# Group loop re-interleaved: one shared scan schedule, weight prefetch before normalisation, norm matmuls inside the second z projection, later low-part subtract

A Trainium2 kernel in Tile, reviewed for correctness before it was run.

## The reference

~~~python
import jax, jax.numpy as jnp
from jax import lax
import numpy as np
D_MODEL = 1024
BATCH = 1
SEQ = 512
DEPTH = 1
N_META = 16
POOL_WIDTH = D_MODEL
POOL_GROUPS = 4
POOL_GROUP_DIM = POOL_WIDTH // POOL_GROUPS
POOL_WINDOWS = (2, 4, 8, 16)
SSM_EXPAND = 2
D_INNER = SSM_EXPAND * D_MODEL
SSM_HEAD_DIM = 64
SSM_HEADS = D_INNER // SSM_HEAD_DIM
SSM_GROUPS = 8
HEADS_PER_GROUP = SSM_HEADS // SSM_GROUPS
D_STATE = 128
CONV_WIDTH = 4
CHUNK = 128
D_XBC = D_INNER + 2 * SSM_GROUPS * D_STATE
D_FF = 4 * D_MODEL
N_BRANCHES = 2
EPS = 1e-5
OFF_POOL = 0
OFF_Z = OFF_POOL + POOL_WIDTH
OFF_XBC = OFF_Z + D_INNER
OFF_DT = OFF_XBC + D_XBC
OFF_GATE = OFF_DT + SSM_HEADS
IN_COLS = OFF_GATE + N_BRANCHES * D_MODEL
kernel_name = "hybrid_pool_ssd_gated_parallel"
def rmsnorm(x, w):
    xf = x.astype(jnp.float32)
    xf = xf * lax.rsqrt(jnp.mean(xf * xf, axis=-1, keepdims=True) + EPS)
    return xf.astype(x.dtype) * w
def pool_mixer(u, w_group, scale):
    bsz, seqlen, _ = u.shape
    ug = u.reshape(bsz, seqlen, POOL_GROUPS, POOL_GROUP_DIM)
    pos = jnp.arange(seqlen)[None, :, None]
    outs = []
    for g, win in enumerate(POOL_WINDOWS):
        xg = ug[:, :, g, :]
        cs = jnp.cumsum(xg.astype(jnp.float32), axis=1)
        shifted = jnp.pad(cs, ((0, 0), (win, 0), (0, 0)))[:, :seqlen]
        count = jnp.minimum(pos + 1, win).astype(jnp.float32)
        mean = (cs - shifted) / count
        outs.append(mean.astype(u.dtype) - xg)
    pooled = jnp.stack(outs, axis=2)
    y = jnp.einsum("blgc,gcd->blgd", pooled, w_group).reshape(bsz, seqlen, POOL_WIDTH)
    return y * scale
def causal_depthwise_conv(x, w, b):
    seqlen = x.shape[1]
    xp = jnp.pad(x, ((0, 0), (CONV_WIDTH - 1, 0), (0, 0)))
    y = b
    for k in range(CONV_WIDTH):
        y = y + xp[:, k:k + seqlen] * w[k]
    return y
def ssd_chunked(x, dt, a, b_mat, c_mat):
    bsz, seqlen = x.shape[0], x.shape[1]
    pad = (-N_META) % CHUNK
    lp = seqlen + pad
    nc = lp // CHUNK
    def fpad(t):
        return jnp.pad(t, [(0, 0), (pad, 0)] + [(0, 0)] * (t.ndim - 2))
    xf = fpad(x).astype(jnp.float32)
    dtf = fpad(dt).astype(jnp.float32)
    bf = fpad(b_mat).astype(jnp.float32).reshape(bsz, nc, CHUNK, SSM_GROUPS, D_STATE)
    cf = fpad(c_mat).astype(jnp.float32).reshape(bsz, nc, CHUNK, SSM_GROUPS, D_STATE)
    xdt = (xf * dtf[..., None]).reshape(bsz, nc, CHUNK, SSM_GROUPS, HEADS_PER_GROUP, SSM_HEAD_DIM)
    a_dt = (dtf * a.astype(jnp.float32)).reshape(bsz, nc, CHUNK, SSM_GROUPS, HEADS_PER_GROUP)
    a_cs = jnp.cumsum(a_dt, axis=2)
    mask = jnp.tril(jnp.ones((CHUNK, CHUNK), dtype=bool))[:, :, None, None]
    diff = a_cs[:, :, :, None] - a_cs[:, :, None, :]
    lmat = jnp.exp(jnp.where(mask, diff, -jnp.inf))
    cb = jnp.einsum("bclgn,bcsgn->bclsg", cf, bf)
    y_diag = jnp.einsum("bclsg,bclsgr,bcsgrp->bclgrp", cb, lmat, xdt)
    decay_states = jnp.exp(a_cs[:, :, -1:] - a_cs)
    states = jnp.einsum("bclgn,bclgr,bclgrp->bcgrpn", bf, decay_states, xdt)
    chunk_decay = jnp.exp(a_cs[:, :, -1])
    def step(h, inp):
        dec, st = inp
        return dec[..., None, None] * h + st, h
    h0 = jnp.zeros((bsz, SSM_GROUPS, HEADS_PER_GROUP, SSM_HEAD_DIM, D_STATE), jnp.float32)
    _, prev = lax.scan(step, h0, (jnp.moveaxis(chunk_decay, 1, 0), jnp.moveaxis(states, 1, 0)))
    prev = jnp.moveaxis(prev, 0, 1)
    y_off = jnp.einsum("bclgn,bcgrpn,bclgr->bclgrp", cf, prev, jnp.exp(a_cs))
    y = (y_diag + y_off).reshape(bsz, lp, SSM_HEADS, SSM_HEAD_DIM)[:, pad:]
    return y.astype(x.dtype)
def mamba2_branch(z, xbc, dt_raw, conv_w, conv_b, dt_bias, a_log, d_skip, norm_w):
    bsz, seqlen, _ = z.shape
    xbc = jax.nn.silu(causal_depthwise_conv(xbc, conv_w, conv_b))
    xs = xbc[..., :D_INNER].reshape(bsz, seqlen, SSM_HEADS, SSM_HEAD_DIM)
    b_mat = xbc[..., D_INNER:D_INNER + SSM_GROUPS * D_STATE].reshape(bsz, seqlen, SSM_GROUPS, D_STATE)
    c_mat = xbc[..., D_INNER + SSM_GROUPS * D_STATE:].reshape(bsz, seqlen, SSM_GROUPS, D_STATE)
    dt = jax.nn.softplus(dt_raw + dt_bias)
    a = -jnp.exp(a_log)
    y = ssd_chunked(xs, dt, a, b_mat, c_mat) + xs * d_skip[:, None]
    y = y.reshape(bsz, seqlen, D_INNER) * jax.nn.silu(z)
    yg = y.reshape(bsz, seqlen, SSM_GROUPS, D_INNER // SSM_GROUPS).astype(jnp.float32)
    yg = yg * lax.rsqrt(jnp.mean(yg * yg, axis=-1, keepdims=True) + EPS)
    return yg.reshape(bsz, seqlen, D_INNER).astype(z.dtype) * norm_w
def setup_inputs(seed: int = 0) -> dict:
    key = jax.random.key(seed)
    ks = jax.random.split(key, 24)
    f32 = jnp.float32
    nrm = lambda k, shape, s: jax.random.normal(k, shape, f32) * s
    dt_init = jnp.exp(jax.random.uniform(ks[9], (DEPTH, SSM_HEADS), f32, np.log(1e-3), np.log(1e-1)))
    return {
        "x": nrm(ks[0], (BATCH, SEQ, D_MODEL), 1.0),
        "meta_tokens": nrm(ks[1], (N_META, D_MODEL), 1.0),
        "mix_norm_w": 1.0 + nrm(ks[2], (DEPTH, D_MODEL), 0.02),
        "w_in": nrm(ks[3], (DEPTH, D_MODEL, IN_COLS), D_MODEL ** -0.5),
        "b_gate": nrm(ks[4], (DEPTH, N_BRANCHES * D_MODEL), 0.02),
        "pool_w_group": nrm(ks[5], (DEPTH, POOL_GROUPS, POOL_GROUP_DIM, POOL_GROUP_DIM), POOL_GROUP_DIM ** -0.5),
        "pool_scale": 1.0 + nrm(ks[6], (DEPTH, POOL_WIDTH), 0.02),
        "w_pool_up": nrm(ks[7], (DEPTH, POOL_WIDTH, D_MODEL), POOL_WIDTH ** -0.5),
        "conv_w": nrm(ks[8], (DEPTH, CONV_WIDTH, D_XBC), CONV_WIDTH ** -0.5),
        "conv_b": nrm(ks[10], (DEPTH, D_XBC), 0.02),
        "dt_bias": dt_init + jnp.log(-jnp.expm1(-dt_init)),
        "a_log": jnp.log(jax.random.uniform(ks[11], (DEPTH, SSM_HEADS), f32, 1.0, 16.0)),
        "d_skip": 1.0 + nrm(ks[12], (DEPTH, SSM_HEADS), 0.02),
        "ssd_norm_w": 1.0 + nrm(ks[13], (DEPTH, D_INNER), 0.02),
        "w_ssd_out": nrm(ks[14], (DEPTH, D_INNER, D_MODEL), D_INNER ** -0.5),
        "w_o": nrm(ks[15], (DEPTH, D_MODEL, D_MODEL), D_MODEL ** -0.5),
        "mlp_norm_w": 1.0 + nrm(ks[16], (DEPTH, D_MODEL), 0.02),
        "w_ff1": nrm(ks[17], (DEPTH, D_MODEL, D_FF), D_MODEL ** -0.5),
        "w_ff2": nrm(ks[18], (DEPTH, D_FF, D_MODEL), 0.5 * D_FF ** -0.5),
        "final_norm_w": 1.0 + nrm(ks[19], (D_MODEL,), 0.02),
    }
def reference(x, meta_tokens, mix_norm_w, w_in, b_gate, pool_w_group, pool_scale, w_pool_up,
              conv_w, conv_b, dt_bias, a_log, d_skip, ssd_norm_w, w_ssd_out, w_o,
              mlp_norm_w, w_ff1, w_ff2, final_norm_w):
    bsz = x.shape[0]
    meta = jnp.broadcast_to(meta_tokens[None].astype(x.dtype), (bsz, N_META, D_MODEL))
    h = jnp.concatenate([meta, x], axis=1)
    for i in range(DEPTH):
        u = rmsnorm(h, mix_norm_w[i])
        proj = u @ w_in[i]
        u_pool = proj[..., OFF_POOL:OFF_Z]
        z = proj[..., OFF_Z:OFF_XBC]
        xbc = proj[..., OFF_XBC:OFF_DT]
        dt_raw = proj[..., OFF_DT:OFF_GATE]
        gates = jax.nn.sigmoid(proj[..., OFF_GATE:] + b_gate[i])
        gate_pool = gates[..., :D_MODEL]
        gate_ssd = gates[..., D_MODEL:]
        y_pool = pool_mixer(u_pool, pool_w_group[i], pool_scale[i]) @ w_pool_up[i]
        y_ssd = mamba2_branch(z, xbc, dt_raw, conv_w[i], conv_b[i], dt_bias[i], a_log[i],
                              d_skip[i], ssd_norm_w[i]) @ w_ssd_out[i]
        h = h + (gate_pool * y_pool + gate_ssd * y_ssd) @ w_o[i]
        v = rmsnorm(h, mlp_norm_w[i])
        hid = jax.nn.relu(v @ w_ff1[i])
        h = h + (hid * hid) @ w_ff2[i]
    out = rmsnorm(h, final_norm_w)
    return out[:, N_META:]
_drawn_inputs = setup_inputs
def setup_inputs(seed=0):
    import zlib
    import numpy as np
    out = dict(_drawn_inputs(seed))
    spreads = {}
    factors = {'mix_norm_w': 3.344,
     'b_gate': 8.0,
     'pool_scale': 6.852,
     'conv_b': 24.968,
     'd_skip': 64.0,
     'ssd_norm_w': 48.392,
     'mlp_norm_w': 16.776,
     'final_norm_w': 8.091}
    for name, (base, spread) in spreads.items():
        noise = np.random.default_rng([zlib.crc32(name.encode()), seed]).standard_normal(out[name].shape)
        drawn = base * np.exp(spread * noise) if base else spread * noise
        out[name] = __import__('jax').numpy.asarray(drawn.astype(out[name].dtype))
    for name, factor in factors.items():
        out[name] = (out[name] * factor).astype(out[name].dtype)
    return out
~~~

## The kernel before

This version passed the check below.

Parts that the change does not touch are left out, as marked.

~~~python
from contextlib import ExitStack
import numpy as np
import concourse.bass as bass
from concourse import mybir
from concourse._compat import with_exitstack
from concourse.masks import make_identity
F32 = mybir.dt.float32
F32R = mybir.dt.float32r
AF = mybir.ActivationFunctionType
ALU = mybir.AluOpType
P = 128
D = 1024
SEQ = 512
NM = 16
L = SEQ + NM
HALF = L // 2
NK = D // P
G = 8
R = 4
HEADS = 32
HEAD = 64
DI = 2048
FF = 4096
EPS = 1e-5
WIN = (2, 4, 8, 16)
OFF_Z = 1024
OFF_XBC = 3072
OFF_DT = 7168
OFF_GATE = 7200
V_MIX, V_BG, V_PS, V_CW, V_CB, V_DS, V_SN, V_MN, V_DTB, V_AL = (
    0, 8, 24, 32, 160, 192, 208, 224, 232, 233)
V_N = 234
GATES_FIRST = 3
GATE_AT = {1: 3, 2: 4, 3: 5, 6: 6}
POOL_ORDER = (3, 2, 1, 0)
MERGE = (0, 4, 1, 5, 2, 6, 3, 7)
WO_ORDER = [(q, i) for q in ("b11", "b12", "b22") for i in range(2)]
WARM = 9
MQ = 80
@with_exitstack
def kernel_body(ctx: ExitStack, tc, xT, x, w, vec, fnw, out):
    nc = tc.nc
    act, dve, pe, pool = nc.scalar, nc.vector, nc.tensor, nc.gpsimd
    const = ctx.enter_context(tc.tile_pool(name="const", bufs=1, side="left"))
    wp = ctx.enter_context(tc.tile_pool(name="wp", bufs=4, side="left"))
    dram = ctx.enter_context(tc.tile_pool(name="dram", bufs=1, space=bass.MemoryType.DRAM))
    psa = ctx.enter_context(tc.tile_pool(name="psa", bufs=2, space=bass.MemoryType.PSUM))
    psb = ctx.enter_context(tc.tile_pool(name="psb", bufs=4, space=bass.MemoryType.PSUM))
    nblk = [0]
    def block_tiles():
        b = nblk[0]
        nblk[0] += 1
        return (b, wp.tile([P, 1024], F32, tag="raw", name=f"raw{b}", bufs=3),
                wp.tile([P, 1024], F32R, tag="whi", name=f"whi{b}"),
                wp.tile([P, 1024], F32R, tag="wlo", name=f"wlo{b}"))
    def block_part(t, c):
        b, raw, hi, lo = t
        nc.sync.dma_start(raw[:, c], w[b, :, c])
        act.copy(hi[:, c], raw[:, c])
        dve.tensor_tensor(lo[:, c], raw[:, c], hi[:, c].bitcast(F32), op=ALU.subtract)
    ahead = []
    depth = [0]
    def block():
        while len(ahead) <= depth[0]:
            ahead.append(block_tiles())
            block_part(ahead[-1], slice(0, 1024))
        return ahead.pop(0)[2:]
    def units():
        while True:
            hi, lo = block()
            for j in range(NK):
                yield hi[:, j * P : (j + 1) * P], lo[:, j * P : (j + 1) * P]
    def mm3(ps, a, b, first, last):
        (ah, al), (bh, bl) = a, b
        pe.matmul(ps, ah, bh, start=first, stop=False)
        pe.matmul(ps, ah, bl, start=False, stop=False)
        pe.matmul(ps, al, bh, start=False, stop=last)
    ident = const.tile([P, P], F32, name="ident")
    make_identity(nc, ident)
    ones_r = const.tile([P, P], F32R, name="ones_r")
    ones_f = const.tile([P, P], F32, name="ones_f")
    dve.memset(ones_f, 1.0)
    dve.tensor_copy(ones_r, ones_f)
    tri = const.tile([P, P], F32, name="tri")
    pool.affine_select(out=tri, in_=ones_f, compare_op=ALU.is_ge, fill=0.0, base=0,
                       pattern=[[1, P]], channel_multiplier=-1)
    sel = const.tile([P, 2, P], F32, name="sel")
    dve.tensor_copy(sel[:, 0, :], ident[:, P - 1 : P].to_broadcast([P, P]))
    dve.tensor_copy(sel[:, 1, :], ident[:, NM - 1 : NM].to_broadcast([P, P]))
    eps = const.tile([P, 1], F32, name="eps")
    dve.memset(eps, EPS)
    vs = const.tile([P, V_N], F32, name="vs")
# ... lines 93 to 95 left out
    dtok = const.tile([P, 2, 4, HEADS], F32, name="dtok")
    dtm = const.tile([NM, 2, HEADS], F32, name="dtm")
    dec = const.tile([P, 4, HEADS], F32, name="dec")
    cdec = const.tile([P, 4, HEADS], F32, name="cdec")
    decm = const.tile([NM, HEADS], F32, name="decm")
    u_stack = ExitStack()
    up = u_stack.enter_context(tc.tile_pool(name="up", bufs=1, side="left"))
    uh = [up.tile([P, 64 + SEQ], F32R, name=f"uh{k}")[:, 64 - NM :] for k in range(NK)]
    ul = [up.tile([P, 64 + SEQ], F32R, name=f"ul{k}")[:, 64 - NM :] for k in range(NK)]
    gc_stack = ExitStack()
    gc = gc_stack.enter_context(tc.tile_pool(name="gc", bufs=2, side="left", reuse_waits="tile"))
    bm = gc.tile([MQ, P], F32R, name="bm", bufs=1)
    xm = gc.tile([MQ, R, HEAD], F32R, name="xm", bufs=1)
    dve.tensor_scalar(bm, ones_f[:MQ], 0.0, None, op0=ALU.mult)
    for i in range(2):
        dve.tensor_scalar(xm[:, 2 * i : 2 * i + 2, :].rearrange("p r d -> p (r d)"), ones_f[:MQ], 0.0, None,
                          op0=ALU.mult)
    m1p = ctx.enter_context(tc.tile_pool(name="m1p", bufs=1, side="right", reuse_waits="tile"))
    m1 = [m1p.tile([P, SEQ], F32, tag=f"m1_{d}", name=f"m1_{d}") for d in range(NK)]
    def psum2(name):
        return psa.tile([P, 1024], F32, tag="mm", name=name)
    def psum1(name):
        return psb.tile([P, 512], F32, tag="s", name=name)
    def proj_step(outs, k, wblk, rhs):
        wh, wl = (t[:, k * P : (k + 1) * P] for t in wblk)
        for o, c in outs:
            pe.matmul(o, wh, rhs[0][k][:, c], start=k == 0, stop=False)
            pe.matmul(o, wh, rhs[1][k][:, c], start=False, stop=False)
        for o, c in outs:
            pe.matmul(o, wl, rhs[0][k][:, c], start=False, stop=k == NK - 1)
    def proj(outs, wblk, rhs):
        for k in range(NK):
            proj_step(outs, k, wblk, rhs)
    def wide(ps, skip=0):
        h = (L - skip) // 2
        runs = [(ps[:, 512 - h : 512], slice(skip, skip + h)),
                (ps[:, 512 : 512 + h], slice(skip + h, L))]
        return runs, ps[:, 512 - h : 512 + h]
    def narrow(ps):
        return [(ps, slice(NM, L))]
    pre_stack = ExitStack()
    pre = pre_stack.enter_context(tc.tile_pool(name="pre", bufs=1, side="right"))
    xt = [pre.tile([P, L], F32, name=f"xt{k}") for k in range(NK)]
    xh = [pre.tile([P, 64 + SEQ], F32R, name=f"xh{k}")[:, 64 - NM :] for k in range(NK)]
    xl = [pre.tile([P, 64 + SEQ], F32R, name=f"xl{k}")[:, 64 - NM :] for k in range(NK)]
    pre.tile([P, 40], F32, name="x_pad")
    rsb = pre.tile([P, L], F32, name="rsb")
    q = pre.tile([P, L], F32, name="q")
    X, U = (xh, xl), (uh, ul)
    H = HEADS
# ... lines 146 to 149 left out
    wdt, wB = block_tiles(), block_tiles()
    b, raw, hi, lo = wdt
    nc.sync.dma_start(raw[:, :256], w[b, :, :256])
    spread = lambda t: t.rearrange("p (k c h) -> p k c h", c=4, h=HEADS)
    once = raw[:, :256].rearrange("p (k h) -> p k h", h=HEADS).unsqueeze(2).to_broadcast([P, NK, 4, HEADS])
    for n in range(WARM):
# ... lines 156 to 159 left out
    def x_split(k):
        act.activation(xh[k], xt[k], AF.Copy, scale=col(V_MIX, k))
        dve.scalar_tensor_tensor(xl[k], xt[k], col(V_MIX, k), xh[k].bitcast(F32),
                                 op0=ALU.mult, op1=ALU.subtract)
    x_load(0)
    act.copy(spread(hi)[:, :2], once[:, :2])
    dve.tensor_tensor(spread(lo)[:, :2], once[:, :2], spread(hi)[:, :2].bitcast(F32), op=ALU.subtract)
    x_split(0)
    block_part(wB, slice(0, 256))
# ... lines 169 to 178 left out
    def square(k):
        if k == 0:
            act.activation(q, xt[k], AF.Square)
        else:
            s = pre.tile([P, L], F32, tag="sq", name=f"sq{k}", bufs=2)
# ... lines 184 to 194 left out
    def col_sums(name, qt, n2, tags, bufs=1):
        qh = n2.tile(list(qt.shape), F32R, tag=tags[0], name=f"qh{name}", bufs=bufs)
        ql = n2.tile(list(qt.shape), F32R, tag=tags[1], name=f"ql{name}", bufs=bufs)
# ... lines 198 to 200 left out
    NT = L // 6
# ... lines 202 to 204 left out
    rs = pre.tile([NT, 6], F32, name="rs")
    rsh = pre.tile([NT, 6], F32R, name="rsh")
    rsl = pre.tile([NT, 6], F32R, name="rsl")
# ... lines 208 to 212 left out
    for t, name in ((rsh, "dgh"), (rsl, "dgl")):
        d = pre.tile([NT, 6, NT], F32R, tag="sq", name=name, bufs=2)
# ... lines 215 to 217 left out
    for i in range(2):
        pb = psum1(f"pb1_{i}")
        c = slice(3 * i, 3 * i + 3)
        for n in range(2):
            pe.matmul(pb[:, : 3 * NT], ones_r[:NT], dg[n][:, c, :].rearrange("p a b -> p (a b)"),
                      start=n == 0, stop=n == 1)
        act.copy(rsb[:, i * HALF : (i + 1) * HALF], pb[:, :HALF])
    dts = ExitStack()
    dp = dts.enter_context(tc.tile_pool(name="dp", bufs=1, side="right"))
    W = P + NM
    def dtile(name):
        return dp.tile([P, W], F32, name=name)
    v, e, s, s2, pl, dt, acs = (dtile(n) for n in ("dv", "de", "ds", "ds2", "dpl", "ddt", "dacs"))
    for c in range(4):
        r = slice(c * H, (c + 1) * H)
        src = pdt[0][r, NM + c * P : NM + (c + 1) * P] if c < 2 else pdt[1][r, (c - 2) * P : (c - 1) * P]
        dve.tensor_tensor(v[r, :P], src, rsb[r, NM + c * P : NM + (c + 1) * P], op=ALU.mult)
    dve.tensor_tensor(v[:, P:], pdt[0][:, :NM], rsb[:, :NM], op=ALU.mult)
    act.activation(e, v, AF.Abs, bias=col(V_DTB, 0))
    act.activation(e, e, AF.Exp, scale=-1.0)
    ea = dp.tile([P, 1], F32, name="ea")
    act.activation(ea, col(V_AL, 0), AF.Exp)
    dve.tensor_scalar(s, e, 2.0, None, op0=ALU.add)
    dve.reciprocal(s, s)
    dve.tensor_tensor(s, s, e, op=ALU.mult)
    dve.tensor_tensor(s2, s, s, op=ALU.mult)
    dve.tensor_scalar(pl, s2, 1.0 / 15, None, op0=ALU.mult)
    for k in range(6, 0, -1):
        dve.scalar_tensor_tensor(pl, pl, 1.0 / (2 * k + 1), s2, op0=ALU.add, op1=ALU.mult)
    dve.scalar_tensor_tensor(pl, pl, 1.0, s, op0=ALU.add, op1=ALU.mult)
    dve.tensor_scalar(v, v, col(V_DTB, 0), 0.0, op0=ALU.add, op1=ALU.max)
    dve.scalar_tensor_tensor(dt, pl, 2.0, v, op0=ALU.mult, op1=ALU.add)
    dve.tensor_scalar(v, dt, ea, -1.0, op0=ALU.mult, op1=ALU.mult)
    for c in (slice(0, P), slice(P, W)):
        n = c.stop - c.start
        dve.tensor_tensor_scan(acs[:, c], ones_f[:, :n], v[:, c], 0.0, op0=ALU.mult, op1=ALU.add)
    acs_d = dram.tile([H, SEQ], F32, name="acs_d")
    for c in range(4):
# ... lines 256 to 265 left out
    pe.matmul(pq[:NM, 128 : 128 + H], sel[:NM, 1, :NM], dtm[:, 1, :], start=True, stop=True)
    fl = lambda t: t.rearrange("p c h -> p (c h)")
    dve.tensor_tensor(fl(dec), pq[:, :128], fl(dtok[:, 1, :, :]), op=ALU.subtract)
    dve.tensor_tensor(decm, pq[:NM, 128 : 128 + H], dtm[:, 1, :], op=ALU.subtract)
    act.activation(fl(dec), fl(dec), AF.Exp)
    act.activation(decm, decm, AF.Exp)
    act.activation(fl(cdec), pq[:, :128], AF.Exp)
    dve.tensor_tensor(decm, dtm[:, 0, :], decm, op=ALU.mult)
    def norm_u():
        for k in range(NK):
            dve.scalar_tensor_tensor(xt[k], xt[k], col(V_MIX, k), rsb, op0=ALU.mult, op1=ALU.mult)
            act.copy(uh[k], xt[k])
            dve.tensor_tensor(ul[k], xt[k], uh[k].bitcast(F32), op=ALU.subtract)
    def conv(dst, src, ct):
        n = dst.shape[-1]
        e = src.shape[-1] - n
        act.activation(dst, src[:, e:], AF.Identity, bias=col(V_CB, ct), scale=col(V_CW, ct * 4 + 3))
        for j in range(1, 4):
            o = max(0, j - e)
            dve.scalar_tensor_tensor(dst[:, o:], src[:, e + o - j : e + n - j],
                                     col(V_CW, ct * 4 + 3 - j), dst[:, o:], op0=ALU.mult, op1=ALU.add)
    def silu(t):
        act.activation(t, t, AF.Silu)
    def group_tiles(g):
        xc = gc.tile([P, 2, L], F32, tag="xc", name=f"xc{g}")
        bt = gc.tile([P, L], F32, tag="bt", name=f"bt{g}")
        ct = gc.tile([P, SEQ], F32, tag="ct", name=f"ct{g}")
        zt = gc.tile([P, 2, SEQ], F32, tag="zt", name=f"zt{g}", bufs=1)
        return xc, bt, ct, zt
    def first_raw(name, ps, skip):
        r = pre.tile([P, L - skip], F32, tag="raw0", name=f"raw0_{name}", bufs=4)
        act.copy(r, ps)
        dve.tensor_tensor(r, r, rsb[:, skip:], op=ALU.mult)
        return r
    def tiles_of(g, cur):
        xc, bt, ct, zt = cur
        return ((bt, 16 + g, 0), (ct, 24 + g, NM - 4), (xc[:, 0, :], 2 * g, 0), (xc[:, 1, :], 2 * g + 1, 0))
    def first_group(cur):
        zt = cur[3]
        for dst, t, skip in tiles_of(0, cur):
            if t == 16:
                view = viewB
            else:
                runs, view = wide(psum2(f"px0_{t}"), skip)
                proj(runs, block(), X)
            conv(dst, first_raw(t, view, skip), t)
            silu(dst)
        ps = psum2("pz0")
        for i in range(2):
            proj(narrow(ps[:, i * SEQ : (i + 1) * SEQ]), block(), X)
        dve.tensor_tensor(zt, ps.rearrange("p (i t) -> p i t", i=2),
                          rsb[:, NM:].unsqueeze(1).to_broadcast([P, 2, SEQ]), op=ALU.mult)
        silu(zt.rearrange("p i t -> p (i t)"))
    def xbc_tile(g, cur, n):
        dst, t, skip = tiles_of(g, cur)[n]
        runs, view = wide(psum2(f"px{g}_{t}"), skip)
        proj(runs, block(), U)
        return lambda: conv(dst, view, t)
    def z_half(ps, i):
        proj(narrow(ps[:, i * SEQ : (i + 1) * SEQ]), block(), U)
    def bc(ap, n):
        return ap.unsqueeze(len(ap.shape)).to_broadcast(list(ap.shape) + [n])
    class Scan:
        def __init__(self, g, cur):
            self.g, self.cur = g, cur
            self.hs = slice(R * g, R * g + R)
            self.abc = gs.tile([P, R, SEQ], F32, tag="abc", name=f"abc{g}")
            nc.gpsimd.dma_start(self.abc, acs_d[self.hs, :].partition_broadcast(P))
            self.dm = self.abc.rearrange("p r (c l) -> p r c l", c=4)
        def turn(self):
            g, hs = self.g, self.hs
            xc, bt, ct, zt = self.cur
            self.xdt = xdt = gs.tile([P, 4, R, 64], F32, tag="xdt", name=f"xdt{g}")
            xdm = gs.tile([NM, R, 64], F32, tag="xdm", name=f"xdm{g}")
            self.btok = gs.tile([P, 3, P], F32, tag="btok", name=f"btok{g}")
            ptb = psum1(f"ptb{g}")
            for c in range(3):
                pe.transpose(ptb[:, c * P : (c + 1) * P], bt[:, tok(c)], ident)
            pe.transpose(ptb[:NM, 3 * P :], bt[:, :NM], ident)
            hi, mid, low = slice(0, NM), slice(32, 32 + NM), slice(64, 64 + NM)
            pbm = ptb[:NM, 3 * P :]
            act.copy(bm[hi], pbm)
            act.copy(bm[mid], pbm)
            act.copy(self.btok.rearrange("p c n -> p (c n)"), ptb[:, : 3 * P])
            dve.tensor_tensor(bm[low], pbm, bm[hi].bitcast(F32), op=ALU.subtract)
            pm = psum1(f"ptm{g}")
            for i in range(2):
                pe.transpose(pm[:NM, i * P : (i + 1) * P], xc[:, i, :NM], ident)
            dve.tensor_tensor(xdm, pm[:NM, :256].rearrange("p (r d) -> p r d", r=R),
                              bc(decm[:, hs], 64), op=ALU.mult)
            dve.tensor_copy(xm[hi], xdm)
            dve.tensor_copy(xm[low], xdm)
            dve.tensor_tensor(xm[mid], xdm, xm[hi].bitcast(F32), op=ALU.subtract)
            for b in range(2):
                pt = psum1(f"ptx{g}_{b}")
                for c in range(2):
                    for i in range(2):
                        o = c * 256 + i * P
                        pe.transpose(pt[:, o : o + P], xc[:, i, tok(2 * b + c)], ident)
                dve.tensor_tensor(xdt[:, 2 * b : 2 * b + 2, :, :],
                                  pt.rearrange("p (c r d) -> p c r d", c=2, r=R),
                                  bc(dtok[:, 0, 2 * b : 2 * b + 2, hs], 64), op=ALU.mult)
            self.xdd = gs.tile([P, 3, R, 64], F32, tag="xdd", name=f"xdd{g}")
            dve.tensor_tensor(self.xdd, xdt[:, :3, :, :], bc(dec[:, :3, hs], 64), op=ALU.mult)
        def spread(self):
            self.eb = gs.tile([P, 2, SEQ], F32, tag="eb", name=f"eb{self.g}")
            ap = self.abc.rearrange("p (i j) l -> p i j l", j=2)
            for j in range(2):
                js = slice(64 * j, 64 * j + 64)
                act.activation(self.eb[js, :, :], ap[js, :, j, :], AF.Exp)
        def spans(self, rs):
            for r in rs:
                for c in range(4):
                    h = R * self.g + r
                    act.activation(self.dm[:, r, c, :], self.dm[:, r, c, :], AF.Relu, scale=-1.0,
                                   bias=dtok[:, 1, c, h : h + 1])
        def decays(self, i):
            d = self.abc[:, 2 * i : 2 * i + 2]
            act.activation(d, d, AF.Exp, scale=-1.0)
        def states(self):
            g, hs, btok, xdd = self.g, self.hs, self.btok, self.xdd
            xc, bt, ct, zt = self.cur
            pc = psum1(f"pcb{g}")
            for c in range(4):
                pe.matmul(pc[:, c * P : (c + 1) * P], bt[:, tok(c)], ct[:, ctok(c)], start=True, stop=True)
            self.cbm = gs.tile([P, 4, P], F32, tag="cbm", name=f"cbm{g}")
            dve.tensor_tensor(self.cbm, pc.rearrange("p (c l) -> p c l", c=4),
                              tri.unsqueeze(1).to_broadcast([P, 4, P]), op=ALU.mult)
            self.st = st = [gs.tile([P, R, 64], F32, tag=f"st{c}", name=f"st{c}_{g}") for c in range(4)]
            pss = [psum1(f"pst{g}_{b}") for b in range(2)]
            pv = [pss[c // 2][:, (c % 2) * 256 : (c % 2) * 256 + 256] for c in range(4)]
            pe.matmul(pv[0], bm, flat(xm), start=True, stop=True)
            for c in range(3):
                pe.matmul(pv[c + 1], btok[:, c, :], xdd[:, c, :, :].rearrange("p r d -> p (r d)"),
                          start=True, stop=True)
            act.copy(flat(st[0]), pv[0])
            for c in range(3):
                dve.tensor_tensor(st[c + 1], st[c], bc(cdec[:, c, hs], 64), op=ALU.mult)
                dve.tensor_tensor(flat(st[c + 1]), flat(st[c + 1]), pv[c + 1], op=ALU.add)
        def scores(self, i):
            d = self.abc[:, 2 * i : 2 * i + 2, :]
            dve.tensor_tensor(d, d, self.cbm.rearrange("p c l -> p (c l)").unsqueeze(1)
                              .to_broadcast([P, 2, SEQ]), op=ALU.mult)
        def outputs(self):
            g, st, ct = self.g, self.st, self.cur[2]
            self.yt = gs.tile([P, 2, SEQ], F32, tag="yt", name=f"yt{g}")
            self.po = [psum1(f"po{g}_{i}") for i in range(2)]
            self.py = [psum1(f"py{g}_{i}") for i in range(2)]
            for i in range(2):
                for c in range(4):
                    pe.matmul(self.po[i][:, c * P : (c + 1) * P],
                              flat(st[c])[:, i * P : (i + 1) * P], ct[:, ctok(c)], start=True, stop=True)
            for i in range(2):
                for c in range(4):
                    for j in range(2):
                        r = 2 * i + j
                        pe.matmul(self.py[i][64 * j : 64 * j + 64, c * P : (c + 1) * P],
                                  self.xdt[:, c, r, :], self.dm[:, r, c, :], start=True, stop=True)
        def gather(self, i):
            xc, zt = self.cur[0], self.cur[3]
            y = self.yt[:, i, :]
            dve.tensor_tensor(y, self.po[i], self.eb[:, i, :], op=ALU.mult)
            dve.tensor_tensor(y, y, self.py[i], op=ALU.add)
            dve.scalar_tensor_tensor(y, xc[:, i, NM:], col(V_DS, 2 * self.g + i), y, op0=ALU.mult, op1=ALU.add)
            dve.tensor_tensor(y, y, zt[:, i, :], op=ALU.mult)
        def squares(self):
            sq = gs.tile([P, 2, SEQ], F32, tag="eb", name=f"sqg{self.g}")
            act.activation(sq, self.yt, AF.Square)
            dve.tensor_tensor(sq[:, 0, :], sq[:, 0, :], sq[:, 1, :], op=ALU.add)
            self.q = col_sums(f"g{self.g}", sq[:, 0, :], gs, ("qh", "ql"))
        def norm(self):
            self.pn = psum1(f"png{self.g}")
            for n in range(2):
                pe.matmul(self.pn, ones_r, self.q[n], start=n == 0, stop=n == 1)
        def root(self):
            self.rs = gs.tile([P, SEQ], F32, tag="cbm", name=f"rs{self.g}")
            act.activation(self.rs, self.pn, AF.Ln, bias=eps, scale=1.0 / 256)
            act.activation(self.rs, self.rs, AF.Exp, scale=-0.5)
        def finish(self):
            for i in range(2):
                y = self.yt[:, i, :]
                dve.scalar_tensor_tensor(y, y, col(V_SN, 2 * self.g + i), self.rs, op0=ALU.mult, op1=ALU.mult)
                yh = yp.tile([P, SEQ], F32R, tag="yh", name=f"yh{self.g}_{i}")
                yl = yp.tile([P, SEQ], F32R, tag="yl", name=f"yl{self.g}_{i}")
                act.copy(yh, y)
                dve.tensor_tensor(yl, y, yh.bitcast(F32), op=ALU.subtract)
                ys.append((yh, yl))
    tok = lambda c: slice(NM + c * P, NM + (c + 1) * P)
    ctok = lambda c: slice(c * P, (c + 1) * P)
    flat = lambda t: t.rearrange("p r d -> p (r d)")
    def gate_pool(d, first=False):
        ps = psum2(f"pgp{d}")[:, :SEQ]
        proj(narrow(ps), block(), X if first else U)
        if first:
            dve.tensor_tensor(m1[d], ps, rsb[:, NM:], op=ALU.mult)
        act.activation(m1[d], m1[d] if first else ps, AF.Sigmoid, bias=col(V_BG, d))
    cur = group_tiles(0)
    first_group(cur)
    for d in range(GATES_FIRST):
        gate_pool(d, True)
    norm_u()
    dts.close()
    pre_stack.close()
    gs = gc_stack.enter_context(tc.tile_pool(name="gs", bufs=1, side="left", reuse_waits="tile"))
    yp = ctx.enter_context(tc.tile_pool(name="yp", bufs=8, side="right", reuse_waits="tile"))
    acc_stack = ExitStack()
    accp = acc_stack.enter_context(tc.tile_pool(name="accp", bufs=1, side="right", reuse_waits="tile"))
    acc = [accp.tile([P, SEQ], F32, tag=f"acc{d}", name=f"acc{d}") for d in range(NK)]
    ys = []
    def ssd_out(d, ps, ks):
        wh, wl = block()
        for n, k in enumerate(ks):
            c = slice(n * P, (n + 1) * P)
            mm3(ps, (wh[:, c], wl[:, c]), ys[k], n == 0, n == len(ks) - 1)
    half = {}
    def out_half(d):
        if d % 2 == 0:
            half[0] = psum2(f"pso{d}")
        ps = half[0][:, (d % 2) * SEQ : (d % 2 + 1) * SEQ]
        ssd_out(d, ps, range(8))
        act.copy(acc[d], ps)
    part = units()
    def out_part(d):
        ps = psum2(f"psp{d}")[:, :SEQ]
        for k in range(8, 14):
            mm3(ps, next(part), ys[k], k == 8, k == 13)
        dve.tensor_tensor(acc[d], acc[d], ps, op=ALU.add)
    depth[0] = 2
    late = None
    with tc.manual_schedule(engines={mybir.EngineType.PE, mybir.EngineType.Activation, mybir.EngineType.DVE}):
        for g in range(G):
            sc = Scan(g, cur)
            last = g + 1 == G
            if not last:
                nxt = group_tiles(g + 1)
                tile_ = lambda n: xbc_tile(g + 1, nxt, n)
            sc.turn()
            if last or g == 4:
                step = out_part if last else out_half
                sc.spread()
                step(0)
                sc.spans((0, 1))
                sc.states()
                step(1)
                sc.decays(0)
                sc.spans((2,))
                step(2)
                sc.spans((3,))
                sc.decays(1)
                sc.scores(0)
                sc.scores(1)
                sc.outputs()
                step(3)
                sc.gather(0)
                step(4)
                sc.gather(1)
                sc.squares()
                step(5)
                step(6)
                sc.norm()
                step(7)
                sc.root()
                sc.finish()
                if last:
                    break
                convs = tile_(0)
                convs()
                tile_(1)()
                tile_(2)()
                tile_(3)()
            else:
                after = tile_(0)
                if late is not None:
                    late.root()
                    late.finish()
                    late = None
                sc.spread()
                after()
                sc.states()
                after = tile_(1)
                sc.spans((0, 1))
                sc.decays(0)
                sc.spans((2,))
                after()
                after = tile_(2)
                sc.spans((3,))
                sc.decays(1)
                sc.scores(0)
                sc.scores(1)
                after()
                sc.outputs()
                after = tile_(3)
                sc.gather(0)
                sc.gather(1)
                after()
            gate = GATE_AT.get(g)
            xc, bt, ct, zt = nxt
            silus = lambda: [silu(t) for t in (bt, ct, xc.rearrange("p i t -> p (i t)"))]
            ps = psum2(f"pz{g + 1}")
            z_half(ps, 0)
            if g != 4:
                sc.squares()
                if gate is None:
                    silus()
                    late = sc
                sc.norm()
            z_half(ps, 1)
            if gate is not None:
                sc.root()
                sc.finish()
            if g == 4 or gate is not None:
                silus()
            act.activation(zt.rearrange("p i t -> p (i t)"), ps, AF.Silu)
            if gate is not None:
                gate_pool(gate)
            cur = nxt
    depth[0] = 0
    gc_stack.close()
    gp_stack = ExitStack()
    gtp = gp_stack.enter_context(tc.tile_pool(name="gtp", bufs=2, side="left", reuse_waits="tile"))
    pool_stack = ExitStack()
    gp = pool_stack.enter_context(tc.tile_pool(name="gp", bufs=2, side="left", reuse_waits="tile"))
    wo_stack = ExitStack()
    wop = wo_stack.enter_context(tc.tile_pool(name="wop", bufs=1, side="right", reuse_waits="tile"))
    yps = {}
    def pool_tile(t):
# ... lines 592 to 594 left out
        runs, view = wide(ps, skip)
        proj(runs, block(), U)
        u = gp.tile([P, L], F32, tag="pu", name=f"pu{t}")
        act.copy(u[:, skip:], view)
        s, wdt, lo_ = u, 1, skip
        while wdt < win:
            o = gp.tile([P, L], F32, tag="pw", name=f"pw{t}_{wdt}")
            lo2 = lo_ + wdt
            dve.tensor_tensor(o[:, lo2:], s[:, lo2:], s[:, lo_ : L - wdt], op=ALU.add)
            s, lo_, wdt = o, lo2, 2 * wdt
        dve.scalar_tensor_tensor(s[:, NM:], s[:, NM:], 1.0 / win, u[:, NM:],
                                 op0=ALU.mult, op1=ALU.subtract)
        ph = gp.tile([P, SEQ], F32R, tag="ph", name=f"ph{t}", bufs=3)
        pl_ = gp.tile([P, SEQ], F32R, tag="pl", name=f"pl{t}", bufs=3)
        act.copy(ph, s[:, NM:])
        dve.tensor_tensor(pl_, s[:, NM:], ph.bitcast(F32), op=ALU.subtract)
        return ph, pl_
    def pool_mix(gi, pooled, wgb):
# ... lines 613 to 618 left out
        for j in range(2):
            t = 2 * gi + j
            h = yp.tile([P, SEQ], F32R, tag="yh", name=f"yph{t}")
            l = yp.tile([P, SEQ], F32R, tag="yl", name=f"ypl{t}")
            act.activation(h, ps[j], AF.Copy, scale=col(V_PS, t))
            dve.scalar_tensor_tensor(l, ps[j], col(V_PS, t), h.bitcast(F32),
                                     op0=ALU.mult, op1=ALU.subtract)
            yps[t] = (h, l)
    def gate_ssd(d):
        ps = psum1(f"pgs{d}")
        proj(narrow(ps), block(), U)
        gt = gtp.tile([P, SEQ], F32, tag="gt", name=f"gs{d}")
        act.activation(gt, ps, AF.Sigmoid, bias=col(V_BG, NK + d))
# ... lines 632 to 634 left out
    for d in range(NK):
        ps = psum2(f"psl{d}")[:, :SEQ]
        for k in (14, 15):
            mm3(ps, next(un), ys[k], k == 14, k == 15)
        dve.tensor_tensor(acc[d], acc[d], ps, op=ALU.add)
    wgb = block()
    for n, gi in enumerate(POOL_ORDER):
        nxt = []
        if n < 3:
            nxt.append(pool_tile(2 * POOL_ORDER[n + 1]))
        if n == 0:
            gate_pool(NK - 1)
        if n == 3:
            gts = [gate_ssd(MERGE[0])]
        if n == 2:
            wgb = block()
        pool_mix(gi, pend, wgb)
        if n < 3:
            nxt.append(pool_tile(2 * POOL_ORDER[n + 1] + 1))
        pend = nxt
    pool_stack.close()
    mg_stack = ExitStack()
    mgp = mg_stack.enter_context(tc.tile_pool(name="mgp", bufs=1, side="right", reuse_waits="tile"))
    T1, T2 = slice(0, 256), slice(256, 512)
    F = {}
    def halves(names, src, hi, lo, cs):
        act.copy(hi[:, cs], src)
        dve.tensor_tensor(lo[:, cs], src, hi[:, cs].bitcast(F32), op=ALU.subtract)
        for n, name in enumerate(names):
            c = slice(cs.start + 256 * n, cs.start + 256 * (n + 1))
            F[name] = (hi[:, c], lo[:, c])
    a1h = [mgp.tile([P, SEQ], F32R, name=f"a1h{i}") for i in range(2)]
    a1l = mgp.tile([P, SEQ], F32R, name="a1l")
    def factor11(k, lo):
        hi = a1h[k // 2][:, 256 * (k % 2) : 256 * (k % 2) + 256]
        halves([("A11", k)], acc[k][:, T1], hi, lo, T1)
    def lows(k):
        if k == 0:
            return [mgp.tile([P, SEQ], F32R, name=f"l0_{i}") for i in range(3)]
        return [p.tile([P, SEQ], F32R, tag=f"{t}{d}", name=f"l{k}_{t}{d}")
                for p, t in ((m1p, "m1_"), (accp, "acc")) for d in (k - 1, k + 3)]
    def factors(d):
        k = d % 4
# ... lines 678 to 690 left out
        for names, t, name, lo in ((("S1", "S2"), s12, "sa", ls[0]), (("A12", "A22"), a2, "a2", ls[1]),
                                   (("S4", "S3"), s43, "sb", ls[2])):
            hi = mgp.tile([P, SEQ], F32R, name=f"{name}h{k}")
            halves([(n, k) for n in names], t, hi, lo, slice(0, SEQ))
    woq = {}
    def wo_load(name, i, pool=wop):
        b = nblk[0]
        nblk[0] += 1
        t = pool.tile([P, 1024], F32, name=f"wo{name}_{i}")
        nc.sync.dma_start(t, w[b])
        woq[name, i] = t
    def split(src):
        hi = wp.tile([P, 1024], F32R, tag="whi", name=f"shi{nsplit[0]}")
        lo = wp.tile([P, 1024], F32R, tag="wlo", name=f"slo{nsplit[0]}")
# ... lines 705 to 732 left out
    hp_ = ctx.enter_context(tc.tile_pool(name="hp", bufs=1, side="left", reuse_waits="tile"))
    ht = hp_.tile([P, 4, D], F32, name="ht")
    ssum = hp_.tile([P, 4, 2], F32, name="ssum")
    fw = hp_.tile([P, D], F32, name="fw")
# ... lines 737 to 740 left out
    wo2p = wo2_stack.enter_context(tc.tile_pool(name="wo2p", bufs=1, side="left", reuse_waits="tile"))
    for i in range(2):
        wo_load("b21", i, wo2p)
    vh = [yp.tile([P, SEQ], F32R, tag="yh", name=f"vh{k}") for k in range(NK)]
    vl = [yp.tile([P, SEQ], F32R, tag="yl", name=f"vl{k}") for k in range(NK)]
    def wo_prod(ps, name, wts, start, stop, ts=(0, 1)):
        for b, (wh, wl) in enumerate(wts):
            for t in ts:
                for k2 in range(2):
# ... lines 750 to 754 left out
                    pe.matmul(ps[t], al, wh[:, c], start=False, stop=stop and k == 3, skip_group_check=True)
    def onto(T, half, pst, op, t=None):
        cs = slice(half * 512, (half + 1) * 512)
        if t is None:
# ... lines 759 to 763 left out
    ADD, SUB = ALU.add, ALU.subtract
    junk = m1[3]
    def square_sums(T, half):
        cs = slice(half * 512, (half + 1) * 512)
        for t in (2 * T, 2 * T + 1):
            act.activation(junk, ht[:, t, cs], AF.Square, accum_out=ssum[:, t, half : half + 1])
    def turn(pts, T, half, ts=(0, 1)):
        for kk in range(4):
            k = 4 * half + kk
# ... lines 773 to 834 left out
    def ff1_begin(c, f):
        wh, wl = block()
        return psum1(f"pf{c}_{f}"), wh, wl
    def ff1_part(p, ks, first, last):
        ps, wh, wl = p
        for k in ks:
# ... lines 841 to 855 left out
    tmp = ctx.enter_context(tc.tile_pool(name="tmp", bufs=1, side="left", reuse_waits="tile"))
    hid = ctx.enter_context(tc.tile_pool(name="hid", bufs=2, side="right", reuse_waits="tile"))
    fa = ctx.enter_context(tc.tile_pool(name="fa", bufs=1, side="right"))
    qp = ctx.enter_context(tc.tile_pool(name="qp", bufs=6, side="left", reuse_waits="tile"))
    m2 = fa.tile([P, 4], F32, name="m2")
    be = fa.tile([P, 4], F32, name="be")
    fs = fa.tile([P, 4, 3], F32, name="fs")
    A12, A22, A11, S1, S2, S4, S3 = range(7)
    NC = 8
    rel = {}
    def quarter(tag):
        b = nblk[0]
        nblk[0] += 1
        t = qp.tile([P, 1024], F32, tag="quarter", name=f"{tag}{b}")
        nc.sync.dma_start(t, w[b])
        return t
    def ff1_tile(c, f):
# ... lines 873 to 878 left out
        if f == 0:
            rel[c] = tmp.tile([P, 2, 4, 256], F32, tag="relu", name=f"r{c}")
# ... lines 881 to 887 left out
        hh = hid.tile([P, 2, 7, 256], F32R, tag="hh", name=f"hh{c}")
        hl = hid.tile([P, 2, 7, 256], F32R, tag="hl", name=f"hl{c}")
# ... lines 890 to 896 left out
        s = tmp.tile([P, 2, 4, 256], F32, tag="sums", name=f"s{c}")
# ... lines 898 to 903 left out
        rel[c] = (hh, hl)
    def prod(ps, c, seg, wt, first, last, ts=(0, 1)):
        hh, hl = rel[c]
        wh, wl = wt
# ... lines 908 to 920 left out
    def sum_of(a, b, name, out=None):
        t = out if out is not None else qp.tile([P, 1024], F32, tag="quarter", name=name)
        pool.tensor_tensor(t, a, b, op=ADD)
        return t
    def squares(t, c, n):
        act.activation(junk[:, : c.stop - c.start], ht[:, t, c], AF.Square, accum_out=fs[:, t, n : n + 1])
    outs = {}
    def finish(t, n):
        rt = fa.tile([P, 2], F32, name=f"rt{t}")
# ... lines 930 to 987 left out
    for t in range(4):
        T, st = t // 2, slice((t % 2) * P, (t % 2 + 1) * P)
        n = 0
        for half in range(2):
            parts = [(0, 512)] if half == 0 or t < 3 else [(0, 256), (256, 256)]
            for a, m in parts:
# ... lines 994 to 1009 left out
                if t not in outs:
                    outs[t] = tmp.tile([P, D], F32, tag=("relu", "sums")[t % 2], name=f"out{t}")
# ... lines 1012 to 1015 left out
def _weight_blocks(i):
# ... lines 1017 to 1025 left out
    put(np.concatenate([wdt, np.zeros((P, 1024 - NK * HEADS), wdt.dtype)], 1))
    def group(g, gate_d=None):
        for t in (16 + g, 24 + g, 2 * g, 2 * g + 1):
            put(cols(w_in, OFF_XBC + t * P))
# ... lines 1030 to 1033 left out
    def wg(b):
        put(w_g[2 * b : 2 * b + 2].reshape(2, 2, P, 256).transpose(2, 0, 1, 3).reshape(P, 1024))
    def gate(d):
        put(cols(w_in, OFF_GATE + d * P))
    def pieces(ks):
# ... lines 1039 to 1095 left out
def _vectors(i):
    c = lambda a: a.reshape(-1, P).T
    cw = i["conv_w"][0]
    parts = [
# ... lines 1100 to 1103 left out
        np.tile(i["dt_bias"][0], P // HEADS)[:, None], np.tile(i["a_log"][0], P // HEADS)[:, None],
    ]
    return np.ascontiguousarray(np.concatenate(parts, 1))
def kernel(**inputs):
# ... lines 1108 to 1121 left out
    args = [nc.dram_tensor(n, a.shape, mybir.dt.from_np(a.dtype), kind="ExternalInput").ap()
            for n, a in arrays.items()]
    args.append(nc.dram_tensor("out_dram", (SEQ, D), F32, kind="ExternalOutput").ap())
# ... lines 1125 to 1129 left out
~~~

## The change

The change replaces the two hand-written orders of the SSD group loop with one helper, `scan_with`. The helper places projection or output steps between the scan's stages and, apart from `steps[5]()()` in the eight-step form, delays each step's evacuation until after some scan work. The deferred `late` normalisation goes away: the norm matmuls now run inside the second z projection, so root and finish come before the next group. Two weight blocks are prepared before `norm_u`, and the `bm[low]` subtract moves behind the `xdt` products so that DVE reaches those sooner.

~~~diff
--- before.py
+++ after.py
@@ -60,12 +60,14 @@
         dve.tensor_tensor(lo[:, c], raw[:, c], hi[:, c].bitcast(F32), op=ALU.subtract)
     ahead = []
     depth = [0]
     def block():
-        while len(ahead) <= depth[0]:
+        prepare(depth[0] + 1)
+        return ahead.pop(0)[2:]
+    def prepare(n):
+        while len(ahead) < n:
             ahead.append(block_tiles())
             block_part(ahead[-1], slice(0, 1024))
-        return ahead.pop(0)[2:]
     def units():
         while True:
             hi, lo = block()
             for j in range(NK):
@@ -320,10 +322,14 @@
         dst, t, skip = tiles_of(g, cur)[n]
         runs, view = wide(psum2(f"px{g}_{t}"), skip)
         proj(runs, block(), U)
         return lambda: conv(dst, view, t)
-    def z_half(ps, i):
-        proj(narrow(ps[:, i * SEQ : (i + 1) * SEQ]), block(), U)
+    def z_half(ps, i, between=None):
+        wblk = block()
+        for k in range(NK):
+            if k == 2 and between:
+                between()
+            proj_step(narrow(ps[:, i * SEQ : (i + 1) * SEQ]), k, wblk, U)
     def bc(ap, n):
         return ap.unsqueeze(len(ap.shape)).to_broadcast(list(ap.shape) + [n])
     class Scan:
         def __init__(self, g, cur):
@@ -346,9 +352,8 @@
             pbm = ptb[:NM, 3 * P :]
             act.copy(bm[hi], pbm)
             act.copy(bm[mid], pbm)
             act.copy(self.btok.rearrange("p c n -> p (c n)"), ptb[:, : 3 * P])
-            dve.tensor_tensor(bm[low], pbm, bm[hi].bitcast(F32), op=ALU.subtract)
             pm = psum1(f"ptm{g}")
             for i in range(2):
                 pe.transpose(pm[:NM, i * P : (i + 1) * P], xc[:, i, :NM], ident)
             dve.tensor_tensor(xdm, pm[:NM, :256].rearrange("p (r d) -> p r d", r=R),
@@ -365,8 +370,9 @@
                 dve.tensor_tensor(xdt[:, 2 * b : 2 * b + 2, :, :],
                                   pt.rearrange("p (c r d) -> p c r d", c=2, r=R),
                                   bc(dtok[:, 0, 2 * b : 2 * b + 2, hs], 64), op=ALU.mult)
             self.xdd = gs.tile([P, 3, R, 64], F32, tag="xdd", name=f"xdd{g}")
+            dve.tensor_tensor(bm[low], pbm, bm[hi].bitcast(F32), op=ALU.subtract)
             dve.tensor_tensor(self.xdd, xdt[:, :3, :, :], bc(dec[:, :3, hs], 64), op=ALU.mult)
         def spread(self):
             self.eb = gs.tile([P, 2, SEQ], F32, tag="eb", name=f"eb{self.g}")
             ap = self.abc.rearrange("p (i j) l -> p i j l", j=2)
@@ -462,8 +468,10 @@
     cur = group_tiles(0)
     first_group(cur)
     for d in range(GATES_FIRST):
         gate_pool(d, True)
+    depth[0] = 2
+    prepare(2)
     norm_u()
     dts.close()
     pre_stack.close()
     gs = gc_stack.enter_context(tc.tile_pool(name="gs", bufs=1, side="left", reuse_waits="tile"))
@@ -482,100 +490,84 @@
         if d % 2 == 0:
             half[0] = psum2(f"pso{d}")
         ps = half[0][:, (d % 2) * SEQ : (d % 2 + 1) * SEQ]
         ssd_out(d, ps, range(8))
-        act.copy(acc[d], ps)
+        return lambda: act.copy(acc[d], ps)
     part = units()
     def out_part(d):
         ps = psum2(f"psp{d}")[:, :SEQ]
         for k in range(8, 14):
             mm3(ps, next(part), ys[k], k == 8, k == 13)
-        dve.tensor_tensor(acc[d], acc[d], ps, op=ALU.add)
-    depth[0] = 2
-    late = None
+        return lambda: dve.tensor_tensor(acc[d], acc[d], ps, op=ALU.add)
+    def scan_with(sc, steps):
+        sc.turn()
+        after = steps[0]()
+        sc.spread()
+        sc.spans((0, 1))
+        after()
+        sc.states()
+        after = steps[1]()
+        sc.decays(0)
+        sc.spans((2,))
+        after()
+        after = steps[2]()
+        sc.spans((3,))
+        sc.decays(1)
+        sc.scores(0)
+        sc.scores(1)
+        after()
+        sc.outputs()
+        after = steps[3]()
+        sc.gather(0)
+        if len(steps) > 4:
+            after()
+            after = steps[4]()
+        sc.gather(1)
+        if len(steps) > 4:
+            sc.squares()
+        after()
+        if len(steps) > 4:
+            steps[5]()()
+            sc.norm()
+            after = steps[6]()
+            sc.root()
+            after()
+            after = steps[7]()
+            sc.finish()
+            after()
     with tc.manual_schedule(engines={mybir.EngineType.PE, mybir.EngineType.Activation, mybir.EngineType.DVE}):
         for g in range(G):
             sc = Scan(g, cur)
-            last = g + 1 == G
-            if not last:
-                nxt = group_tiles(g + 1)
-                tile_ = lambda n: xbc_tile(g + 1, nxt, n)
-            sc.turn()
-            if last or g == 4:
-                step = out_part if last else out_half
-                sc.spread()
-                step(0)
-                sc.spans((0, 1))
-                sc.states()
-                step(1)
-                sc.decays(0)
-                sc.spans((2,))
-                step(2)
-                sc.spans((3,))
-                sc.decays(1)
-                sc.scores(0)
-                sc.scores(1)
-                sc.outputs()
-                step(3)
-                sc.gather(0)
-                step(4)
-                sc.gather(1)
-                sc.squares()
-                step(5)
-                step(6)
-                sc.norm()
-                step(7)
-                sc.root()
-                sc.finish()
-                if last:
-                    break
-                convs = tile_(0)
-                convs()
-                tile_(1)()
-                tile_(2)()
-                tile_(3)()
+            if g + 1 == G:
+                scan_with(sc, [lambda d=d: out_part(d) for d in range(NK)])
+                break
+            nxt = group_tiles(g + 1)
+            tiles = [lambda n=n: xbc_tile(g + 1, nxt, n) for n in range(4)]
+            if g == 4:
+                scan_with(sc, [lambda d=d: out_half(d) for d in range(NK)])
+                for t in tiles:
+                    t()()
             else:
-                after = tile_(0)
-                if late is not None:
-                    late.root()
-                    late.finish()
-                    late = None
-                sc.spread()
-                after()
-                sc.states()
-                after = tile_(1)
-                sc.spans((0, 1))
-                sc.decays(0)
-                sc.spans((2,))
-                after()
-                after = tile_(2)
-                sc.spans((3,))
-                sc.decays(1)
-                sc.scores(0)
-                sc.scores(1)
-                after()
-                sc.outputs()
-                after = tile_(3)
-                sc.gather(0)
-                sc.gather(1)
-                after()
+                scan_with(sc, tiles)
             gate = GATE_AT.get(g)
             xc, bt, ct, zt = nxt
-            silus = lambda: [silu(t) for t in (bt, ct, xc.rearrange("p i t -> p (i t)"))]
             ps = psum2(f"pz{g + 1}")
             z_half(ps, 0)
-            if g != 4:
+            def silus():
+                for t in (bt, ct, xc.rearrange("p i t -> p (i t)")):
+                    silu(t)
+            if g == 4:
+                silus()
+                z_half(ps, 1)
+            else:
                 sc.squares()
                 if gate is None:
                     silus()
-                    late = sc
-                sc.norm()
-            z_half(ps, 1)
-            if gate is not None:
+                z_half(ps, 1, sc.norm)
                 sc.root()
                 sc.finish()
-            if g == 4 or gate is not None:
-                silus()
+                if gate is not None:
+                    silus()
             act.activation(zt.rearrange("p i t -> p (i t)"), ps, AF.Silu)
             if gate is not None:
                 gate_pool(gate)
             cur = nxt
~~~

## The check

The check is the build for the chip, then a run in the instruction-level simulator with its race detector on. The run must end, and the outputs must be finite and agree with the reference within bounds. The ways it can end:

A. it passes
B. a data race: two accesses to the same memory (SBUF, PSUM or DRAM) that nothing orders, a PSUM bank conflict among them
C. a semaphore race: a wait that different increments can meet, or an increment or clear that is not ordered with a wait and can change what the wait sees
D. deadlock or hang: instructions wait on each other for ever, whether the build finds the cycle, the simulator stops, or the run times out
E. NaN or inf turns up in an output or on the way
F. wrong values: finite, but they differ from the reference by more than the check allows
G. a read of memory that was never written or still holds another tile's data, or an access out of bounds
H. the build refuses the kernel: no space, an operand or instruction that the hardware rules do not allow, or a check of the builder such as low-precision accumulation
I. the chip stops the program with an error

## The review, before the run

The manual region keeps PE, ACT and DVE in written order. The main risk is therefore a tile whose slot is taken before the written order has passed the last reader of the older tile. A swapped producer and consumer is the second risk.

**PSUM `psb`, 4 slots.** This is the tightest resource.
- In `turn`, `ptb` now lives until the moved `dve.tensor_tensor(bm[low], pbm, ...)`. `ptm` is already read by the `xdm` product before the first `ptx` is written. The live set is `ptb`, `ptx0` and `ptx1`, so at most 3, or 4 if the `ptm` read lags.
- The old `png` could live across `turn` through `late`. Now `sc.root()` reads it before the next `Scan`.
- `states` needs three (`pcb` and two `pst`), all consumed inside it.
- `outputs` needs exactly four (`po`, `py`). Nothing else is live there, and both gathers precede `norm` on every path.

**PSUM `psa`, 2 slots.**
- Every deferred `after()` runs before the next step is taken, and exactly once. With 4 steps, the last `after()` follows `gather(1)`. With 8 steps, steps 3 to 7 are each drained, including `steps[5]()()`.
- `pso` pairs use separate banks of one tile.
- `pz` is read by the zt Silu before `gate_pool` takes another tile.

**Single-buffer `gs` tags.**
- `eb`: `spread`, then both gathers, then `squares` reuses it.
- `cbm`: `states` and `scores`, then `rs` in `root`, read by `finish` before the next `states`.
- `yt`: finished before the next `gather`.
- `qh`/`ql`: written by `squares` and read by `norm`, which always follows.
- `abc`: `spread` reads the raw sums before `spans` overwrites them. `decays(0)` follows `spans((0, 1))`, and `decays(1)` follows spans 2 and 3. `scores` follows `states`.

**`yp`, 8 slots.** Group 4's `finish` writes `ys[8]` and `ys[9]` over `ys[0]` and `ys[1]`. `steps[7]()` puts its matmuls before `sc.finish()`, so PE's last read comes earlier in order. The final group reads `ys[8..13]` and writes 14 and 15 over the old 6 and 7. `finish` runs in group order, so list positions hold.

**Weights.**
- Consumption order is unchanged: four tiles, two z halves and a gate, with eight output blocks first for g = 4.
- `prepare(2)` takes the same next two indices that the first loop `block()` used to take, and `norm_u` calls no block.
- At depth 2, one block is in use and two are ahead, which fits the four `whi`/`wlo` slots. `raw` has three and is released by the lo subtract.

**`bm`.** DVE still writes `bm[low]` before `states` runs `pe.matmul(pv[0], bm, ...)`. Rows 16–31 and 48–63 keep their initial zeros. ACT's reads of the same PSUM bank come earlier in the code, on one tile whose accesses are tracked by bank.

**`z_half` with `between`.** The norm group opens and closes in a `psb` bank while the `pz` half is open in a `psa` bank. A start flag clears written-bits only in its own 2 KiB bank (the Trainium skill, "PSUM — Partial Sum Buffer"), so `pz` keeps accumulating. The k order and start/stop flags equal those of `proj`.

**Silus.** Each path calls `silus()` exactly once before the next `turn`: g = 4, gate None, and gate set. The convs for all four tiles are emitted before it. `zt` has one buffer, and it is rewritten only after both gathers.

**Closures.** `d=d` and `n=n` are bound. `g` and `nxt` are used within their own iteration. `ps` is local to each step call.

**Numerics and space.** Operands and accumulation order are the same. No pool or tag was added.

Least trust goes to the longer life of `ptb` across the `ptx` tiles in `turn`, and next to the `ys` slot reuse around `steps[7]` and `finish`. Both close on the counts above.

Chances: A 93%, B 1.5%, C 0.5%, D 2%, E 0.5%, F 1%, G 0.5%, H 0.8%, I 0.2%.

Forecast: A

## The result

The version passed the check. It also gave the right result on a Trainium2 chip.

## An earlier try

An earlier version of this change deadlocked:

~~~text
DeadlockException: Deadlock detected!
Tile abc6_3864 (needed by I-3865, InstDMACopy from kernel.py::339) is waiting for a slot of tag 'abc' of pool 'gs' (bufs=1); all of that tag's slots are held by abc5_3417.
Tile yh4_0_3075 (needed by I-3077, InstTensorCopy from kernel.py::456) is waiting for a slot of tag 'yh' of pool 'yp' (bufs=8); all of that tag's slots are held by yh0_0_1271, yh0_1_1276, yh1_0_1715, yh1_1_1720, yh2_0_2194, yh2_1_2199, yh3_0_2673, yh3_1_2678.
Tile raw49_3235 (needed by I-3238, InstDMACopy from kernel.py::58) is waiting for a slot of tag 'raw' of pool 'wp' (bufs=3); all of that tag's slots are held by raw46_3085, raw47_3117, raw48_3176.
If the tiles on a line above must be live at the same time, raise bufs= for their tag or give some of them another tag.
  line 1116, in kernel: with tile.TileContext(nc) as tc:
~~~

From that version to this one:

~~~diff
--- before.py
+++ after.py
@@ -524,21 +524,22 @@
         sc.gather(1)
         if len(steps) > 4:
             sc.squares()
         after()
         if len(steps) > 4:
             steps[5]()()
             sc.norm()
             after = steps[6]()
             sc.root()
+            after()
+            after = steps[7]()
             sc.finish()
             after()
-            steps[7]()()
     with tc.manual_schedule(engines={mybir.EngineType.PE, mybir.EngineType.Activation, mybir.EngineType.DVE}):
         for g in range(G):
             sc = Scan(g, cur)
             if g + 1 == G:
                 scan_with(sc, [lambda d=d: out_part(d) for d in range(NK)])
                 break
             nxt = group_tiles(g + 1)
             tiles = [lambda n=n: xbc_tile(g + 1, nxt, n) for n in range(4)]
             if g == 4:
~~~

## Which parts matter

Each of these was run through the same check:

- the change without its part at lines 369 to 369 (from `dve.tensor_tensor(self.xdd, xdt[:, :3, :, :], bc(dec[:, :3, hs], 64), `) of the kernel before: passed the check

## Why

The riskiest place is the reuse of `yp` slots in group 4, and the earlier try decides it.

Tag `yh` has 8 slots. When group 4 reaches `sc.finish()`, they hold `yh0_0` to `yh3_1`. `out_half` reads all eight for every d: `ssd_out(d, ps, range(8))`. The last reader is therefore step 7.

In the earlier try the order was `sc.finish()`, `after()`, `steps[7]()()`. Counting one number per tile and per instruction places everything in code order:
- `finish` has its first copy at I-3077, the waiter for `yh4_0_3075`. The second half ends at 3083.
- The copy of `acc[6]` is 3084.
- Step 7's `block()` then creates `raw46_3085`, as printed. After two tiles, the DMA, the copy and the subtract, its 24 matmuls run from 3091 to 3114.
- The same count lands on `raw47_3117`, `raw48_3176` and `raw49_3235`.

So the waiter came before the last readers of the eight holders. Inside `tc.manual_schedule` ACT keeps the written order, so ACT stopped at I-3077. The split `act.copy(hi[:, c], raw[:, c])` of block 46, at 3089, stayed behind it. That explains why `raw46`, `raw47` and `raw48` held all three `raw` slots while `raw49` waited. `abc5` is released only by group 5's scan, later still, so `abc6` waited as well.

This version writes `after()`, `after = steps[7]()`, `sc.finish()`. The last reads of `ys[0..7]` now come before the first write of `yh4_0`, and the build finds an order.

The message does not say what kept PE from running step 7. Its weights are block 44, whose split was emitted at step 5. Step 7's writes to the shared `pso6` tile may have waited for the `acc[6]` copy at 3084, which was behind I-3077 on ACT, though this is not likely: the two use different banks of that tile, and accesses to a PSUM tile are tracked by bank. The repair moved both `after()` and step 7, so no run separates the two moves.

The other places hold by order in the code:
- **`psa`, 2 slots.** Each deferred evacuation runs before the next step is called. Calling a further `steps[n]()` before `after()` can add a live tile, except where an odd `out_half` step shares its partner's tile (not run).
- **`psb`, 4 slots.** `ptb` lives until the moved subtract, beside `ptx` 0 and 1. `outputs` takes all four slots, and both `gather` calls read them before `norm` asks for one.
- **Second z projection.** `norm` starts its own group in a `psb` bank while `pz` is open in `psa`. A start flag clears written-bits only in its own bank and quadrants, as the Trainium skill's "PSUM — Partial Sum Buffer" states. Putting both in one bank would lose partial sums (not run).
- **`cbm`, `eb`, `yt`.** With `late` gone, `root` and `finish` are written before the next group's `states` and `gather`.

The run with a part left out names line 369, the place of the inserted `bm[low]` subtract. The deletion is at line 350. If only the insertion was dropped, `bm[low]` kept its initial zeros, so one rounding-size correction on the 16 meta tokens was missing and the check still passed. If the deletion was undone too, the run only shows that the subtract also passes at its old position. Either way, a pass does not prove the moved subtract's values; what the code shows is that it is written before its reader, `pe.matmul(pv[0], bm, flat(xm), start=True, stop=True)`.

## On a chip

The check's race detector counts an unordered PSUM bank conflict as a race; on the chip, the skill's PSUM page says, two engines meeting in one bank and quadrant raise an error instead of stalling. Here the result states that this version also gave the right result on a Trainium2 chip. That result is not a proof for other timings.

## The review in hindsight

The forecast was right, and the deciding step is in the `yp` paragraph: "`steps[7]()` puts its matmuls before `sc.finish()`, so PE's last read comes earlier in order." That is exactly the order the earlier try lacked, and the review tied it to the 8 slots and to `ys[0]` and `ys[1]`.

One flaw is the ranking. The review put the longer life of `ptb` first for least trust and the `ys` reuse second. The earlier try shows that the `ys` reuse had no slack: moving step 7 and the evacuation before it to the other side of `finish` deadlocked the build. The `ptb` count never exceeded the four `psb` slots.

The review also closed `bm` by reading the code, with no numeric test. That was sound; the run with line 369 left out passed and so gives no numeric support for that line.

## What to carry to other kernels

When evacuation or output steps are interleaved by hand with code that writes a new generation of tiles, list for each tag the last reader of the oldest generation and check that it is written before the first write of the new one. With as many tiles live as slots, one step on the wrong side of that write can be enough for a build-time deadlock, and the other stuck tags in the message may only be queued behind it. Counting tile and instruction numbers from the code can place waiter and holder exactly. A passing check does not show that a small correction term is computed, because the bounds may be wider than the term.
